# A change to a kernel

A Trainium2 kernel in raw Bass. Each change is traced through the code before it is run; then its result is given, and at the end why.

## The inputs

From the reference program:

~~~python
D_MODEL = 1024
BATCH = 1
SEQ = 256
DEPTH = 2
GRID_W = 64
CTX_LEN = 256
N_MIXERS = 3
D_FF = 4 * D_MODEL
DEEPNORM_ALPHA = (2 * DEPTH) ** 0.25
DEEPNORM_BETA = (8 * DEPTH) ** -0.25
LN_EPS = 1e-5
RMS_EPS = 1e-6
GLA_HEADS = 4
GLA_DK = D_MODEL // 2
GLA_DV = D_MODEL
GLA_HK = GLA_DK // GLA_HEADS
GLA_HV = GLA_DV // GLA_HEADS
GLA_RANK = 16
GLA_GATE_NORM = 16.0
GLA_CHUNK = 64
GLA_IN = 2 * GLA_DK + 2 * GLA_DV + 2 * GLA_RANK
SSD_DI = 2 * D_MODEL
SSD_HEADDIM = 64
SSD_HEADS = SSD_DI // SSD_HEADDIM
SSD_GROUPS = 8
SSD_REP = SSD_HEADS // SSD_GROUPS
SSD_STATE = 128
SSD_CONV = 5
SSD_CHUNK = 64
SSD_GN = SSD_GROUPS * SSD_STATE
SSD_CONV_DIM = SSD_DI + 2 * SSD_GN
SSD_IN = SSD_DI + SSD_CONV_DIM + 2 * SSD_HEADS
HY_ORDER = 2
HY_SHORT = 3
HY_EMB = 33
HY_FW = 64
HY_DECAY_TARGET = 1e-2
HY_FAST_DECAY = 0.3
HY_SLOW_DECAY = 1.5
HY_FILTER_GAIN = 0.05
HEAD_DIM = 64
N_SLOTS = D_MODEL // HEAD_DIM
CONV_CH = D_MODEL // 2
CONV_W = 3
NA_HEADS = N_SLOTS // 2
NA_ROWS = 8
def setup_inputs(seed=0):
    out = dict(first_inputs(seed))
    for name, value in second_inputs(seed + 1).items():
        if name != "x":
            out[name + "_2"] = value
    return out
def setup_inputs(seed=0):
    import zlib
    import numpy as np
    out = dict(_drawn_inputs(seed))
    spreads = {}
    factors = {'gla_b_a2': 3.145,
     'gla_norm': 6.79,
     'ssd_conv_b': 6.527,
     'ssd_d': 5.824,
     'ssd_norm': 6.71,
     'ev_q_g_2': 8.0,
     'ev_k_g_2': 8.0,
     'ev_rpb_2': 8.0,
     'od_cq_g_2': 8.0,
     'od_ck_g_2': 8.0,
     'od_sink_2': 8.0,
     'od_dq_g_2': 8.0,
     'od_dk_g_2': 8.0,
     'od_lam_q2_2': 8.0,
     'od_lam_k2_2': 8.0,
     'od_subln_g_2': 4.792}
    for name, (base, spread) in spreads.items():
        noise = np.random.default_rng([zlib.crc32(name.encode()), seed]).standard_normal(out[name].shape)
        drawn = base * np.exp(spread * noise) if base else spread * noise
        out[name] = jnp.asarray(drawn.astype(out[name].dtype))
    for name, factor in factors.items():
        out[name] = (out[name] * factor).astype(out[name].dtype)
    return out
~~~

## The kernel

This version passes the check below. Parts that the changes do not touch are left out, as marked.

~~~python
from contextlib import ExitStack
import itertools
import math
import numpy as np
import concourse.bass as bass
from concourse import mybir
F32 = mybir.dt.float32
ALU = mybir.AluOpType
ACT = mybir.ActivationFunctionType
AX = mybir.AxisListType
P = 128
EXP_LN = "natural_log_exp_and_others"
D = 1024
KD = D // P
LAT = 256
CTX = 256
TOK = LAT + CTX
# ... lines 18 to 20 left out
NBANK = 6
SLOTS = 4
SLOT = 4096
NEG = -1e30
ARENA = 23936
# ... lines 26 to 32 stand in the diff
    c[:, C_ID:C_ID + P] = np.eye(P)
    c[:, C_TRIF:C_TRIF + P] = i[:, None] <= i[None, :]
# ... lines 35 to 65 left out
class Signal:
    def __init__(self, sem):
        self.sem, self.made, self.seen = sem, 0, {}
# ... lines 69 to 71 left out
    def taken(self, who, n=1):
        self.seen[who] = self.seen.get(who, 0) + n
        return self.sem, self.seen[who]
    def passed(self, who, n=1):
        self.seen[who] = self.seen.get(who, 0) + n
class Chain:
    def __init__(self, eng, sem):
        self.eng, self.sem, self.n = eng, sem, 0
# ... lines 80 to 83 left out
    def wait(self, n=None):
        self.eng.wait_ge(self.sem, self.n if n is None else n)
class Banks:
    def __init__(self, banks, full, free):
        self.banks, self.full_sem, self.free_sem, self.base = banks, full, free, 0
        self.count = len(free)
# ... lines 90 to 96 left out
    def full(self, eng, i):
        eng.wait_ge(self.full_sem, self.base + i + 1)
        return self.banks[(self.base + i) % self.count]
    def freed(self, eng, i):
        g = self.base + i
        eng.wait_ge(self.free_sem[g % self.count], g // self.count + 1)
    def release(self, eng, i):
        eng.drain().then_inc(*self.free(i))
    def free(self, i):
        return self.free_sem[(self.base + i) % self.count], 1
class Weights:
    def __init__(self, slots, landed):
        self.slots, self.landed, self.plan, self.done = slots, landed, [], []
        self.dmas = [0] * SLOTS
    def block(self, pe, pieces, kt):
        n = len(self.plan)
        self.plan.append((pieces, kt))
        self.dmas[n % SLOTS] += len(pieces)
        pe.wait_ge(self.landed[n % SLOTS], 16 * self.dmas[n % SLOTS])
        return self.view(n)
# ... lines 117 to 120 left out
    def view(self, n):
        pieces, kt = self.plan[n]
        cols = sum(p.shape[-1] for p in pieces)
        return self.slots[n % SLOTS][:, 0:kt * cols].rearrange("p (k c) -> p k c", k=kt)
    def used(self, sem, count):
        self.done.append((sem, count))
class Ring:
    def __init__(self, landed):
        self.landed, self.dmas = landed, [0] * len(landed)
        self.plan, self.done, self.vacant, self.second_pass = [], [], {}, None
# ... lines 131 to 138 left out
    def block(self, pe, pieces, kt):
        n = len(self.plan)
        at = self.place(kt * sum(p.shape[-1] for p in pieces))
        self.plan.append((pieces, kt, at))
        self.dmas[n % len(self.landed)] += len(pieces)
        pe.wait_ge(self.landed[n % len(self.landed)], 16 * self.dmas[n % len(self.landed)])
        return self.view(n)
    def view(self, n):
        return self.plan[n][2][1].rearrange("p (k c) -> p k c", k=self.plan[n][1])
    def used(self, sem, count):
        self.done.append((sem, count))
    def overlapped(self, n):
        name, _, a, b = self.plan[n][2]
# ... lines 152 to 160 left out
def build(nc, I, out, stop=None):
    ctx = ExitStack()
    with ctx:
        def sb(name, shape):
            return ctx.enter_context(nc.sbuf_tensor(name, shape, F32))
        def sem(name):
            return ctx.enter_context(nc.semaphore(name))
# ... lines 168 to 172 left out
        arena = sb("arena", [P, ARENA])
# ... lines 174 to 180 left out
        banks_t = [ctx.enter_context(nc.psum_tensor(f"bank{i}", [P, 512], F32)) for i in range(NBANK)]
# ... lines 182 to 187 left out
        full_sem = sem("products")
        free_sem = [sem(f"bank_free{i}") for i in range(NBANK)]
        W = Weights(slots, [sem(f"weights_landed{i}") for i in range(SLOTS)])
        signals = {}
        BLOCKS = 11
        R = Ring([sem(f"rows_landed{i}") for i in range(BLOCKS)])
        def S(name):
            if name not in signals:
                signals[name] = Signal(sem(name))
            return signals[name]
# ... lines 198 to 204 left out
        rows, col = [], {}
# ... lines 206 to 229 left out
        NT = -(-NR // P)
# ... lines 231 to 277 left out
        ada_cols_bank, ada_rows_bank = banks_t[NBANK], banks_t[NBANK + 1]
# ... lines 279 to 428 left out
        even_guest = (rooms(arena_at(11264, D), arena_at(12288, D))[0:2] + rooms(arena_at(0, D))[0:1],
                      condition_rows(arena_at(21760, 2 * D), both_sides))
# ... lines 431 to 558 left out
        class Norm:
            def __init__(self, ln, m, q, T, snake, rms=False):
                self.ln, self.m, self.q, self.T, self.snake, self.rms = ln, m, q, T, snake, rms
                self.sides = 2 if T == TOK and not rms else 1
                self.products = 1 if ln is None else 2 + rms
                self.at, self.acc, self.sq = KD, n_acc, rl
            def tile(self, eng, B, k):
                B.freed(eng, k)
# ... lines 567 to 590 left out
            def dve_tile(self, dve, B, ch, k):
# ... lines 592 to 601 left out
                if k:
# ... lines 603 to 605 left out
                    dve.wait_ge(S("sq_used").sem, S("sq_used").made)
# ... lines 607 to 632 left out
            def root(self, act, ch, src, T, **kw):
                ch.wait(ch(act.activation(rstds[0][:, 0:T], src, ACT.Ln, **kw)))
                act.activation(rstds[0][:, 0:T], rstds[0][:, 0:T], ACT.Exp, scale=-0.5).then_inc(*S("root").given())
            def dve_end(self, dve, B, ch):
# ... lines 637 to 656 left out
                for k in range(KD):
# ... lines 658 to 661 left out
                    if self.sides == 2:
                        dve.wait_ge(S("normed").sem, S("normed").made)
# ... lines 664 to 668 left out
            def dve_rms(self, dve, ch, T):
                for k in range(KD):
                    dve.tensor_tensor(uT[:, k, 0:T], hT[:, k, 0:T], rstds[0][:, 0:T], ALU.mult)\
                       .then_inc(*S("normed").given())
                    if T == TOK:
                        dve.wait_ge(S("normed").sem, S("normed").made)
# ... lines 675 to 684 left out
            def act_end(self, act, B, ch):
# ... lines 686 to 695 left out
                if not self.rms:
                    self.act_modulate(act, hT)
                    act.wait_ge(S("u_lat").sem, S("u_lat").made)
# ... lines 699 to 718 left out
        def feature_major(pe, B, i, w, c0, x, kt, t0, t1, m=P, ready=None):
# ... lines 720 to 727 left out
        def first_features(pe, B, tiles, T):
            T = T if isinstance(T, tuple) else (T,) * len(tiles)
            both = max(T) == TOK
            banks = [B.empty(pe, i) for i, w, c0, m in tiles]
            for k in range(KD):
# ... lines 733 to 735 left out
                for (i, w, c0, m), bank, t in zip(tiles, banks, T):
# ... lines 737 to 739 left out
        def token_major(pe, B, i, w, c0, c1, x, kt, t):
            bank = B.empty(pe, i)
            for k in range(kt):
                ins = pe.matmul(bank[:, 0:c1 - c0], x[:, k, t * P:t * P + P], w[:, k, c0:c1], start=(k == 0),
                                stop=(k == kt - 1))
# ... lines 745 to 752 stand in the diff
                self.x, self.kt, self.m, self.q, self.T, self.snake = x, kt, m, q, T, snake
# ... lines 754 to 765 stand in the diff
                if self.norm:
                    self.norm.act_begin(act)
# ... lines 768 to 772 left out
            def dve(self, dve, B, ch):
                if self.norm:
                    self.norm.dve_begin(dve, ch)
                    self.norm.dve_ctx_sums(dve, ch)
                if self.gated:
# ... lines 778 to 783 stand in the diff
                    y = bank[:, 0:LAT]
                    if self.gated:
# ... lines 786 to 791 left out
                    elif self.snake:
# ... lines 793 to 803 left out
        class Tiles:
            def __init__(self, v):
                u, n = v.shape[1] // 2, v.shape[2] // 2
                self.u, self.n = u, n
                self.c11, self.c12 = v[:, 0:u, 0:n], v[:, 0:u, n:2 * n]
                self.c21, self.c22 = v[:, u:2 * u, 0:n], v[:, u:2 * u, n:2 * n]
                self.second = v[:, u:2 * u, :].rearrange("p u (s t) -> p u s t", s=2)
# ... lines 811 to 814 left out
        class Seven:
            ORDER = ("11", "12", "S1", "22", "S2", "S4", "S3")
            TOKENS = {"S1": 1, "22": 2, "S3": 1}
            def __init__(self, x, at, room=None):
                kt, T = x.shape[1], x.shape[2]
                h, n = kt // 2, T // 2
                room = room or h * n
                self.h, self.n = h, n
                self.x11, self.x12 = x[:, 0:h, 0:n], x[:, 0:h, n:T]
                self.x21, self.x22 = x[:, h:kt, 0:n], x[:, h:kt, n:T]
                self.t1, (self.t2, self.t3, self.t4) = self.x12, (arena_at(at + i * room, h, n) for i in range(3))
                self.right = {"11": self.x11, "12": self.x21, "S1": self.t1, "22": self.t4, "S2": self.t2, "S4": self.x22,
                              "S3": self.t3}
# ... lines 828 to 831 left out
            def token_sum(self, dve, step):
                made = S("token_sums")
                if step > 1:
                    dve.wait_ge(made.sem, made.made)
                out, a, b = {1: (self.t1, self.x12, self.x11), 2: (self.t2, self.x22, self.t1),
                             4: (self.t4, self.t2, self.x21), 3: (self.t3, self.t2, self.x11)}[step]
                dve.tensor_tensor(out, a, b, ALU.subtract).then_inc(*made.given())
# ... lines 839 to 858 left out
            def pool(pool, B, w, at):
                made = S("weight_sums")
                a11, a12, a21, a22 = Seven.blocks(w)
                c = a11.shape[2] // 2
                def halves_of(out, x, y, op):
                    pool.tensor_tensor(out[:, :, 0:c], x[:, :, 0:c], y[:, :, 0:c], op)
                    pool.tensor_tensor(out[:, :, c:2 * c], x[:, :, c:2 * c], y[:, :, c:2 * c], op)\
                        .then_inc(*made.given())
                halves_of(a21, a21, a22, ALU.add)
                B.full(pool, at("11"))
                pool.wait_ge(made.sem, made.made)
                halves_of(a11, a21, a11, ALU.subtract)
                B.full(pool, at("12"))
                pool.wait_ge(made.sem, made.made)
# ... lines 873 to 904 left out
        class Hidden(Stage):
# ... lines 906 to 918 left out
            def made(self, tiles):
                return S("hid_done").sem, self.quads_before + -(-tiles // 4)
            def pe_units(self, pe, B, columns):
                views = {}
                for i, (q, name) in enumerate(self.order):
# ... lines 924 to 930 left out
                    if name == "S3":
                        W.used(full_sem, B.base + i + 1)
# ... lines 933 to 946 left out
            def __init__(self, w1, T, guest=None, ctx=False):
                self.guest, self.ctx, self.w1 = guest, ctx, w1
                self.lay(T, 32, 8, 32 * T)
                self.products = 56 + (KD if ctx else 0)
# ... lines 951 to 990 left out
            def __init__(self, w1, w3, T, guest=None):
                self.guest = guest
                nf = w1.shape[1] // P
                self.w = (w1, w3)
                self.quad = [(c, min(4, nf - c)) for c in range(0, nf, 4)]
                self.lay(T, nf, 2 * len(self.quad), nf * T + 4 * T)
                self.other = arena_at(nf * T, 4, T)
                self.products = len(self.order)
# ... lines 999 to 1037 left out
            def __init__(self, w, src, m, q, norm, guest=None):
                self.w, self.src, self.m, self.q, self.norm, self.guest = w, src, m, q, norm, guest
                self.T, kt = src.T, src.hid.shape[1]
                cut = 2 * -(-kt // 4)
                self.chunks = [(0, cut), (cut, kt)]
                self.sevens = [Seven(src.hid[:, a:b, :], kt * self.T, cut // 2 * self.T // 2) for a, b in self.chunks]
                self.order = [(c, u, name) for c in range(2) for u in range(self.NU) for name in Seven.ORDER]
                self.index = {ev: i for i, ev in enumerate(self.order)}
                self.products = len(self.order) + norm.products
                self.blocks = []
                self.before = sum(2 * s.NU for s in down_stages)
                down_stages.append(self)
                norm.at, norm.tile = len(self.order), self.tile_done
                norm.acc = [arena_at(512 * i, TOK) for i in range(2)]
                norm.sq = [arena_at(1024 + 512 * i, TOK) for i in range(2)]
                self.out = halves[:, :, 0:self.T]
# ... lines 1054 to 1090 left out
            def add(self, dve, j, f, s, cols):
                return dve.scalar_tensor_tensor(out=hT[:, f, cols], in0=self.out[:, j, cols],
                                                scalar=self.m[:, 8 * self.q + f, s:s + 1], in1=hT[:, f, cols], op0=ALU.mult,
                                                op1=ALU.add)
# ... lines 1095 to 1166 left out
            def __init__(self, guest):
                self.guest = guest
# ... lines 1169 to 1246 left out
        class GlaScan(Stage):
# ... lines 1248 to 1251 left out
            def __init__(self):
                order = []
                for s in range(6):
                    order += [("score", s, 0), ("turn", s, 0), ("out", s, 0), ("out", s, 1), ("kv", s, 0), ("kv", s, 1)]
                    order += [("sum", s - 1, 0)] if s - 1 in self.gates else []
                order += [("score", 6, 0), ("score", 7, 0), ("out", 6, 0), ("out", 6, 1), ("out", 7, 0), ("out", 7, 1),
                          ("sum", 6, 0), ("sum", 7, 0)]
                self.order = order
                self.index = {ev: i for i, ev in enumerate(order)}
                self.products = len(order)
# ... lines 1262 to 1426 left out
            def dve(self, dve, B, ch):
                self.ends(dve, ch, 1)
                for s, (z, t, n) in enumerate(self.steps):
# ... lines 1430 to 1454 left out
                    for b in range(2 if n < 3 else 0):
                        i = self.index["kv", s, b]
                        bank = B.full(dve, i)
                        for j in range(2):
                            h = 2 * b + j
                            src = bank[:, j * 256:j * 256 + 256]
# ... lines 1461 to 1471 left out
        NG = 8
        s_z = arena_at(0, 16, LAT)
        s_y = arena_at(4096, 16, LAT)
# ... lines 1475 to 1490 left out
        s_el, s_lw = (s_tot[:, 256 * i:256 * i + 256].rearrange("p (t h) -> p t h", t=4) for i in range(2))
        s_square = [arena_at(11168 + 512 * i, 2, LAT) for i in range(2)]
# ... lines 1493 to 1503 stand in the diff
                order = [("project", 0, j) for j in range(4)] + [("dt", 0, 0), ("convolve", 0, 0), ("decay", 0, 0)]
                def order_has(kind, n):
                    return (kind, n, 0) in order
                z, gated, summed = gates(self.Z_START), 0, 0
# ... lines 1508 to 1510 left out
                for g in range(NG):
# ... lines 1512 to 1517 left out
                    order += [("silu", g, 3), ("turn", g, 2), ("turn", g, 3), ("decays", k0, 0), ("decays", k0 + 1, 0)]
                    order += [("turn", g, 0), ("turn", g, 1), ("products", k0, 0), ("products", k0 + 1, 0)]
                    order += [("state", k0, 0), ("decays", k0 + 2, 0), ("state", k0 + 1, 0), ("decays", k0 + 3, 0)]
                    order += [("sums", k0 + 4, 0), ("products", k0 + 2, 0), ("products", k0 + 3, 0), ("overlap", g, 0)]
                    order += [("sums", k0 + 5, 0), ("state", k0 + 2, 0), ("state", k0 + 3, 0)]
                    order += [("decays", k0 + 4, 0), ("decays", k0 + 5, 0)]
                    if g == NG - 1:
                        z = gates(self.Z_LAST)
                    for n in range(4, 8):
# ... lines 1527 to 1538 stand in the diff
                            order += [("gate", gated, 0)]
                            gated += 1
                        if n in (5, 7) and order_has("gate", summed):
                            order += [("total", summed, 0)]
# ... lines 1543 to 1548 stand in the diff
                    kind, k, _ = ev
                    count = dict(project=1, dt=1, cum=2, z=1, turn=1, overlap=1, sums=1).get(kind, 0)
                    if kind == "products":
# ... lines 1552 to 1557 left out
            def tile(self, g, j):
                return [2 * g, 2 * g + 1, 16 + g, 24 + g][j]
# ... lines 1560 to 1564 left out
            def pe(self, pe, B):
                w_in = I["ssd_w_in"][0]
                w = None
                for ev in self.order:
                    kind, k, j = ev
                    i = self.index.get(ev)
                    if kind == "project":
# ... lines 1572 to 1579 left out
                        if j == 3:
                            W.used(full_sem, B.base + i + 1)
                    if kind == "dt":
# ... lines 1583 to 1589 left out
                        W.used(full_sem, B.base + i + 1)
                    if kind == "z":
                        w_z = W.block(pe, [w_in[:, k * P:k * P + P]], KD)
                        feature_major(pe, B, i, w_z, 0, uT, KD, 0, LAT)
                        W.used(full_sem, B.base + i + 1)
# ... lines 1595 to 1626 left out
                    if kind == "products":
# ... lines 1628 to 1641 left out
                            i += 1
                        if n < 6:
# ... lines 1644 to 1649 stand in the diff
                            ins = pe.matmul(ada_cols_bank[:, 0:LAT], one, s_square[k % 2][:, f, :], start=(k == f == 0),
                                            stop=(k == NG - 1 and f == 1))
                        ins.then_inc(*S("gate_summed").given())
            def act(self, act, B, ch):
                ch.wait(ch(act.activation(alog[:, :], alog[:, :], ACT.Exp)))
                for ev in self.order:
# ... lines 1656 to 1698 left out
                    if kind == "gate":
# ... lines 1700 to 1706 left out
                        act.wait_ge(S("squares").sem, S("squares").made)
                        for f in (2 * k, 2 * k + 1):
                            act.activation(s_y[:, f, :], s_y[:, f, :], ACT.Copy, scale=vc("ssd_norm", f))\
                               .then_inc(*S("gated").given())
                act.wait_ge(*S("gate_summed").taken("act", 2))
                ch.wait(ch(act.activation(s_root, ada_cols_bank[:, 0:LAT], ACT.Ln, scale=1.0 / 2048, bias=eps_col[RMS_EPS])))
# ... lines 1713 to 1819 left out
        m_y = arena_at(0, KD, TOK)
# ... lines 1821 to 1846 left out
        class EvenProject(Stage):
            joined = True
            FLIPS = [(raw, first, heads, c) for raw, first, heads in m_braw for c in range(0, heads * 384, 512)]
            def __init__(self, guest):
                self.guest = guest
                order = [("q", j) for j in range(4)]
                for j in range(4):
                    order += [("k", j), ("sum", j)]
                for j in range(4):
                    order += [("b", j), ("sum", 4 + j)]
                for j in range(4):
                    order += [("c", j), ("flip", 2 * j), ("flip", 2 * j + 1)]
                order += [("u", j) for j in range(4)] + [("v", j) for j in range(4)]
                order = [ev for ev in order if ev[0] != "flip" or ev[1] < len(self.FLIPS)]
                self.order, self.index = order, {ev: i for i, ev in enumerate(order)}
                self.products = len(order)
            def head(self, n):
                return (m_q if n < 4 else m_k)[:, n % 4, :], "ev_q_g_2" if n < 4 else "ev_k_g_2"
            def pe(self, pe, B):
                S("rstd_used").passed("pe", 8)
                w_in, first = I["ev_w_in_2"][0], dict(b=0, c=512, u=1024, q=1536, k=2048, v=2560)
                for i, (kind, j) in enumerate(self.order):
# ... lines 1869 to 1877 left out
                    elif kind == "flip":
                        raw, _, heads, c = self.FLIPS[j]
                        if j == 0:
                            pe.wait_ge(S("moe_loads").sem, 16 * 16)
                        src = raw.rearrange("p h m c -> p (h m c)")[:, c:min(c + 512, heads * 384)]
# ... lines 1883 to 1887 left out
                    if kind in first and j == 3:
                        W.used(full_sem, B.base + i + 1)
            def act(self, act, B, ch):
                t = I["ev_rpb_2"]
                for b in range(2):
                    for raw, first, heads in m_braw:
                        for h in range(heads):
                            src = bass.AP(tensor=t.tensor, offset=(first + h) * 15 * 31 + (5 - b) * 31 + 15 - 63,
                                          ap=[[1, GRID], [31, 6], [1, GRID]])
                            act.dma_start(raw[64 * b:64 * b + 64, h, :, :], src).then_inc(S("moe_loads").sem, 16)
# ... lines 1898 to 1913 left out
            def dve(self, dve, B, ch):
                dve_link(ch, dve.memset(arena[:, 15872:15872 + 8 * (LAT + 2)], 0.0))
                for i, (kind, j) in enumerate(self.order):
# ... lines 1917 to 1919 left out
                    if kind in "qk":
                        x, _ = self.head(j if kind == "q" else 4 + j)
                        dve.tensor_copy(x, B.full(dve, i)[:, :]).then_inc(*S("head").given())
                        B.release(dve, i)
                    if kind == "sum":
                        x, gain = self.head(j)
# ... lines 1926 to 1936 left out
                    if kind == "u":
# ... lines 1938 to 1949 left out
                        dve_link(ch, dve.tensor_tensor(m_y[:, j, :], m_y[:, j, :], m_g[:, j, :], ALU.mult))
                    if kind == "v" and j % 2 == 0:
                        bank = B.full(dve, i)
                        dve.tensor_copy(m_v[:, j, 0:512], bank[:, :]).then_inc(*B.free(i))
        LAM_INIT = 0.8 - 0.6 * math.exp(-0.3)
# ... lines 1955 to 1975 stand in the diff
            def scored(self, n):
                if n >= len(self.items):
                    return []
                return [n] if not self.paired(n) else [] if n % 2 else [n, n + 1]
            def pair_pe(self, pe, B, n):
                its = self.items[n:n + 2]
                banks = [B.empty(pe, self.order["s", n + a, 0]) for a in range(2)]
# ... lines 1983 to 1990 left out
                for it, bank in zip(its, banks):
# ... lines 1992 to 1995 left out
            def stats(self, n, j):
                o = 12 * (n % 4) + 6 * j
# ... lines 1998 to 2003 stand in the diff
                        if n % 2 == 0:
                            self.pair_pe(pe, B, n)
                    elif kind == "s":
                        q, k = it["maps"][j]
                        pe.matmul(B.empty(pe, i)[:, 0:nk], q, k, start=True, stop=True).then_inc(full_sem, 1)
                    elif kind == "t":
# ... lines 2010 to 2016 left out
                    elif kind == "o":
                        B.freed(pe, self.order["t", n, 0])
                        bank = B.empty(pe, i)
                        w = it["v"][0].shape[1]
                        for t, v in enumerate(it["v"]):
                            ins = pe.matmul(bank[:, 0:w], m_pt[n % 2][:, t * P:t * P + P], v, start=(t == 0),
# ... lines 2023 to 2029 stand in the diff
                        for t, x in enumerate(src):
                            ins = pe.transpose(bank[:, t * P:t * P + P], x, ident)
                        ins.then_inc(full_sem, 1)
            def act(self, act, B, ch):
                N = len(self.items)
                for n in range(-self.ahead, N + 1):
# ... lines 2036 to 2061 left out
            def dve(self, dve, B, ch):
                N, (pr, before) = len(self.items), S("pr").taken("dve", 0)
                for n in range(-self.ahead, N + 2):
                    if n + self.ahead < N:
# ... lines 2066 to 2076 left out
                        if len(it["maps"]) == 2:
                            (den, _, rc, eps), (den1, _, rc1, _) = (self.stats(n + self.ahead, j)[2:6] for j in range(2))
                            s0, s1 = (self.score(n + self.ahead, j) for j in range(2))
                            dve.wait_ge(pr, before + self.maps[n + self.ahead])
# ... lines 2081 to 2085 left out
                    if 0 <= n - 1 < N:
# ... lines 2087 to 2095 left out
                                dve_link(ch, dve.tensor_tensor(den, den, es, ALU.add))
                            dve_link(ch, dve.reciprocal(rc, den))
# ... lines 2098 to 2104 stand in the diff
                            ins = dve.tensor_copy(dst, bank[:, 0:P * len(src)])
                        else:
                            ins = dve.tensor_scalar(dst, bank[:, 0:P * len(src)], gain, None, ALU.mult)
                        ins.then_inc(*B.free(i))
                S("pr").passed("dve", self.maps[-1])
        def even_attention():
            rows = m_o.rearrange("p (t c) -> p t c", t=4)
            items, turns = [], {}
            for f, t in itertools.product(range(4), range(4)):
                for h in (2 * f, 2 * f + 1):
                    r, lat = 64 * (h % 2), t < 2
                    ks = 0 if lat else LAT
                    items.append(dict(
                        maps=[(m_q[r:r + 64, f, t * P:t * P + P], m_k[r:r + 64, f, ks:TOK])], nk=TOK - ks, sink=None,
                        bias=m_bias[:, h, 2 - 2 * t:6 - 2 * t, :].rearrange("p m c -> p (m c)") if lat else None,
                        v=[m_v[:, j, h * 64:h * 64 + 64] for j in range(ks // P, 4)], sub=False,
# ... lines 2121 to 2127 stand in the diff
            items, turns, window, diff = [], {}, {}, {}
            for f, t in itertools.product(range(4), range(2)):
                for h in (2 * f, 2 * f + 1):
                    r = 64 * (h % 2)
                    window[h, t] = len(items)
                    items.append(dict(
                        maps=[(m_ql[r:r + 64, f, t * P:t * P + P], m_k[r:r + 64, h // 4, :])], nk=TOK, sink=h,
                        bias=late_const(C_SWA + t * LAT, LAT), sub=False,
                        v=[m_v[:, j, 64 * (h // 4):64 * (h // 4) + 64] for j in range(4)],
# ... lines 2137 to 2143 stand in the diff
                    maps=[(m_ql[64 * i:64 * i + 64, 4 + d, t * P:t * P + P], m_k[64 * i:64 * i + 64, 2 + d, :])
                          for i in range(2)], nk=TOK, sink=None, bias=None, sub=True,
# ... lines 2146 to 2152 stand in the diff
            def __init__(self):
                tiles = [("cq", j) for j in range(4)] + [("dq", j) for j in range(4)] + [("ck", 0)]
                tiles += [("cv", j) for j in range(4)] + [("dk", j) for j in range(4)] + [("dv", j) for j in range(4)]
                heads = [tile for tile in tiles if tile[0] in ("cq", "dq", "ck", "dk")]
                self.heads, order, sums, turns = heads, [], 0, 0
                for i, tile in enumerate(tiles):
                    order.append(tile)
                    if i >= 4 and sums < len(heads) and tiles.index(heads[sums]) < i:
# ... lines 2161 to 2185 left out
            def pe(self, pe, B):
                first = dict(cq=0, dq=512, ck=1024, dk=1280, dv=1792)
                for kind, j in self.order:
# ... lines 2189 to 2224 left out
                    if (kind, j) in (("cq", 3), ("dq", 3), ("cv", 3), ("dk", 3), ("dv", 3)):
                        W.used(full_sem, B.base + i + 1)
            def act(self, act, B, ch):
# ... lines 2228 to 2230 left out
                for kind, j in self.order:
# ... lines 2232 to 2234 left out
                    if kind == "square":
                        x, _, T = self.head(j)
# ... lines 2237 to 2244 left out
            def dve(self, dve, B, ch):
# ... lines 2246 to 2250 left out
                for kind, j in self.order:
                    i = self.index.get((kind, j))
                    if (kind, j) in self.heads:
                        x, _, T = self.head(self.heads.index((kind, j)))
# ... lines 2255 to 2290 left out
        class Router(Stage):
# ... lines 2292 to 2294 left out
            def pe(self, pe, B):
# ... lines 2296 to 2301 left out
                W.used(full_sem, B.base + self.LOGITS + 1)
# ... lines 2303 to 2407 left out
            def __init__(self, name, at, first, last):
                self.name, self.at, self.first, self.last = name, at, first, last
                self.shape = (P, I[name].shape[3])
# ... lines 2411 to 2415 left out
        class Experts(Stage):
            def __init__(self, n):
                self.n = n
                self.groups = [4] * NE if n else FIRST_GROUPS
                self.first = [32 * sum(self.groups[:at]) for at in range(NE + 1)]
                every = self.first[NE]
                self.joined = n == 0
                self.x = arena_at(5120 if n else 18304, KD, every)
                self.sel = arena_at(18304 if n else 2048, 2, every)
                self.selg = arena_at(20352 if n else 2048 + 2 * every, 2, every)
                order = [("gather", half_, k) for half_ in range(2) for k in range(KD)] + [("slots", 0, i) for i in range(4)]
                for e in range(NE):
                    order += [("hidden", e, i) for i in range(2 * self.groups[e])]
                    if e:
                        order += [("scatter", e - 1, i) for i in range(4)]
                    order += [("output", e, i) for i in range(self.groups[e])]
                order += [("scatter", NE - 1, i) for i in range(4)]
                self.order = order
                self.index = {ev: i for i, ev in enumerate(order)}
                self.products = len(order)
# ... lines 2436 to 2480 left out
            def output_pe(self, pe, B, e):
# ... lines 2482 to 2484 left out
                for a, b in QCUTS:
# ... lines 2486 to 2493 left out
                    if b < QT:
                        ins.then_inc(*used.given())
                        R.used(used.sem, used.made)
                    else:
                        R.used(B.full_sem, B.base + self.index["output", e, self.groups[e] - 1] + 1)
# ... lines 2499 to 2509 left out
            def pe(self, pe, B):
# ... lines 2511 to 2516 left out
                if self.n == 0:
                    R.vacant["arena"] = [(B.full_sem, B.base + self.index["slots", 0, 3] + 1)]
# ... lines 2519 to 2533 left out
            def act(self, act, B, ch):
                self.gather_act(act, B, 0)
                self.gather_act(act, B, 1)
                if self.n:
                    act.wait_ge(*S("hid_turned").taken("act", FIRST_GROUPS[-1]))
# ... lines 2539 to 2612 left out
        class Store(Stage):
            products = 4
# ... lines 2615 to 2632 left out
        M = mods
# ... lines 2634 to 2640 left out
        ada01, ada10, ada11 = six(0, 1, (0, 1)), six(1, 0, range(6)), six(1, 1, (0, 1))
        even_places = [3, 3] + [4] + [p + d for p in (6, 8, 10, 12, 14, 16, 18, 20, 23, 26) for d in (0, 1)] + [28]
        stages = [Start(), Modulate()]
        stages += [GlaProject(AdaGuest(six(0, 0, range(6))[2:], early, early_guest)), GlaScan(),
                   Residual(I["gla_w_out"][0], y8, KD, M[0], 2, TOK, True, norm=Norm(0, M[0], 3, TOK, False),
                            ready=lambda pe, k: k % 4 == 0 and pe.wait_ge(S("gla_y").sem, 7 + k // 4))]
        hid = HiddenRelu2(I["ffn_w1"][0], TOK, AdaGuest(ada01[0:4], spread(5, 52, 32), hidden_guest))
# ... lines 2648 to 2669 stand in the diff
        stages += [Experts(n) for n in range(2)]
        if stop is not None:
            stages, loop_at = stages[:mark[stop]], None
        STAGE_NAMES[:] = [type(s).__name__ for s in stages] + ["Store"]
# ... lines 2674 to 2676 left out
        block = ctx.enter_context(nc.Block())
# ... lines 2678 to 2684 left out
        def run(name, eng, ch):
            B, own = Banks(banks_t, full_sem, free_sem), Banks(banks_t, expert_full, expert_free)
            barriers = [0]
            def stage(n, st):
# ... lines 2689 to 2694 left out
                banks = own if isinstance(st, Experts) else B
# ... lines 2696 to 2710 left out
        def _(pe):
            run("pe", pe, None)
        @block.scalar
        def _(act):
            run("act", act, Chain(act, chain_sem["act"]))
        @block.vector
        def _(dve):
            run("dve", dve, Chain(dve, chain_sem["dve"]))
        @block.gpsimd
        def _(pool):
# ... lines 2721 to 2730 left out
        def _(sync):
            def stream():
                for n, (pieces, kt) in enumerate(W.plan):
                    if n >= SLOTS:
                        sync.wait_ge(*W.done[n - SLOTS])
                    v = W.view(n)
                    at = 0
                    for piece in pieces:
                        c = piece.shape[-1]
                        sync.dma_start(v[:, :, at:at + c], piece.rearrange("(k p) c -> p k c", p=P))\
                            .then_inc(W.landed[n % SLOTS], 16)
                        at += c
            def stream_experts(blocks):
                sync.wait_ge(S("ranked").sem, 1)
                chosen = {}
                for n in blocks:
                    pieces, kt, _ = R.plan[n]
# ... lines 2748 to 2750 left out
                    for piece in pieces:
                        if piece.at not in chosen:
                            chosen[piece.at] = sync.value_load(experts_at[0:1, piece.at:piece.at + 1], min_val=0, max_val=NE - 1)
                        src, c = piece.source(chosen[piece.at]), piece.shape[-1]
                        sync.dma_start(v[0:src.shape[0], :, at:at + c], src).then_inc(R.landed[n % BLOCKS], 16)
# ... lines 2756 to 2787 left out
~~~

## The check

Each version is built for the chip and then run in the instruction-level simulator with its race detector on. The run must end, and the outputs must be finite and agree with the reference within bounds. A version can fail by a data race, a semaphore race, a deadlock, NaN or inf, wrong values, a read of memory that it has not written, or a refusal by the build. The simulator fills memory that was never written with NaN and refuses most reads of bytes that still belong to an earlier tile.

## Change 1, to the kernel above

~~~diff
--- before.py
+++ after.py
@@ -26,7 +26,7 @@
 C_ID, C_TRIF, C_TRIB, C_ONE, C_HALF, C_COL, C_FLIP, C_IOTA, C_RANK, C_CAP = 0, 128, 256, 384, 512, 640, 704, 832, 960, 968
 C_KEPT = 976
 C_ROT, C_DUP, C_SWA, C_COS, C_SIN, C_END = 976, 1104, 1360, 1872, 2128, 2384
-RANKS, FIRST_GROUPS = (0, 4, 2, 5, 1, 6, 3, 7), (4, 2, 3, 2, 4, 2, 3, 2)
+RANKS, FIRST_GROUPS = (4, 0, 5, 2, 6, 1, 7, 3), (2, 4, 2, 3, 2, 4, 1, 3)
 def constants():
     c = np.zeros((P, C_END), np.float32)
     i = np.arange(P)
@@ -745,8 +745,8 @@
             ins.then_inc(full_sem, 1)
         class Residual(Stage):
             products = KD
-            def __init__(self, w, x, kt, m, q, T, snake, norm=None, gated=False, ready=None):
-                self.norm, self.gated = norm, gated
+            def __init__(self, w, x, kt, m, q, T, snake, norm=None, gated=False, ready=None, begun=None):
+                self.norm, self.gated, self.begun = norm, gated, begun
                 self.ready = ready or (lambda pe, k: pe.wait_ge(*S("gated").taken("pe")))
                 self.joined = gated or ready is not None
                 self.products = KD + (norm.products if norm else 0)
@@ -754,12 +754,19 @@
                 self.per = min(4, SLOT // (kt * P))
                 self.w = w
             def pe(self, pe, B):
+                begun = 0
+                if self.begun:
+                    if self.gated:
+                        pe.wait_ge(*S("gated").taken("pe", 2))
+                    self.begun.finish(pe, B)
+                    begun = self.begun.n
                 for c in range(0, KD, self.per):
-                    w = W.block(pe, [self.w[:, c * P:(c + self.per) * P]], self.kt)
-                    for j in range(self.per):
+                    w = W.block(pe, [self.w[:, c * P:(c + self.per) * P]], self.kt) if c or not begun else self.begun.block
+                    for j in range(max(begun - c, 0), self.per):
                         ready = self.ready if self.joined and c == j == 0 else None
                         feature_major(pe, B, c + j, w, j * P, self.x, self.kt, 0, self.T, ready=ready)
-                    W.used(full_sem, B.base + c + self.per)
+                    if max(begun - c, 0) < self.per:
+                        W.used(full_sem, B.base + c + self.per)
                 if self.norm:
                     self.norm.pe(pe, B)
             def act(self, act, B, ch):
@@ -778,6 +785,8 @@
                     dve.wait_ge(*S("root").taken("dve"))
                 for k in range(KD):
                     bank = B.full(dve, k)
+                    if self.begun and k < self.begun.n:
+                        bank = self.begun.tile(k)
                     def add(h, y, s):
                         return dve.scalar_tensor_tensor(out=h, in0=y, scalar=self.m[:, 8 * self.q + k, s:s + 1], in1=h,
                                                         op0=ALU.mult, op1=ALU.add)
@@ -1493,11 +1502,33 @@
         s_add = [arena_at(12192 + LAT * i, LAT) for i in range(2)]
         s_t1, s_t2 = (halves[:, 1, 256 * i:256 * i + 256].rearrange("p (t h) -> p t h", t=4) for i in range(2))
         s_root = rstds[1][:, 0:LAT]
+        class Begun:
+            def __init__(self, w, x, kt, n, per, banks, each):
+                self.w, self.x, self.kt, self.n, self.per, self.banks, self.each = w, x, kt, n, per, banks, each
+                self.T, self.k = x.shape[2], [0] * n
+            def tile(self, j):
+                return self.banks[j // self.each][:, j % self.each * self.T:j % self.each * self.T + self.T]
+            def add(self, pe, tiles, k1):
+                if not any(self.k):
+                    self.block = W.block(pe, [self.w[:, 0:self.per * P]], self.kt)
+                for j in tiles:
+                    for k in range(self.k[j], k1):
+                        ins = pe.matmul(self.tile(j), self.block[:, k, j * P:j * P + P], self.x[:, k, :],
+                                        start=(j % self.each == k == 0),
+                                        stop=(j % self.each == self.each - 1 and k == self.kt - 1))
+                    self.k[j] = k1
+                return ins
+            def finish(self, pe, B):
+                for b in range(0, self.n, self.each):
+                    self.add(pe, range(b, b + self.each), self.kt).then_inc(full_sem, self.each)
+                if self.n == self.per:
+                    W.used(full_sem, B.base + self.n)
         class Ssd(Stage):
             joined = True
             steps = [(0, 2), (1, 3), (0, 3), (1, 2), (0, 0), (1, 1), (0, 1), (1, 0)]
             Z_START, Z_TURN, Z_LAST = 2, (2, 2, 2, 2, 2, 2, 0, 2), 0
-            def __init__(self):
+            def __init__(self, begun):
+                self.begun = begun
                 zs = iter(range(16))
                 def gates(n):
                     return [next(zs) for _ in range(n)]
@@ -1527,12 +1558,16 @@
                         k = k0 + n
                         if g + 1 < NG:
                             order += [("project", g + 1, n - 4)]
+                        elif n == 4:
+                            order += [("begin", 0, 0)]
                         elif n - 4 < len(z):
                             order += [("z", z[n - 4], 0)]
                         order += [("products", k, 0)]
                         if n > 4 and g + 1 < NG:
                             order += [("convolve", g + 1, n - 5)]
                         order += [("state", k, 0)]
+                        if (g, n) == (NG - 1, 5):
+                            order += [("begin", 1, 0)]
                         if n < 6:
                             order += [("spread", k + 2, 0), ("sums", k + 2, 0), ("decays", k + 2, 0)]
                         if n in (4, 6) and gated < g and ("zsilu", 2 * gated + 1, 0) in order:
@@ -1543,6 +1578,7 @@
                             summed += 1
                 order += [("zsilu", i, 0) for i in z]
                 for n in range(summed, NG):
+                    order += [("begin", 2, 0)] * (n == NG - 1)
                     order += [("gate", n, 0)] * (n >= gated) + [("total", n, 0)]
                 self.order, self.index, i = order, {}, 0
                 for ev in order:
@@ -1644,6 +1680,11 @@
                             bank = B.empty(pe, i)
                             pe.matmul(bank[:, 0:256], s_xb[:, g % 2, t * 384 + 256:t * 384 + 384], s_xw[k % 2][:, :, :],
                                       start=True, stop=True).then_inc(full_sem, 1)
+                    if kind == "begin":
+                        tiles, k1 = (((0,), 12), ((1,), 12), ((0, 1), 14))[k]
+                        if k != 1:
+                            pe.wait_ge(*S("gated").taken("pe", k1 if k == 0 else 2))
+                        self.begun.add(pe, tiles, k1)
                     if kind == "total":
                         pe.wait_ge(*S("squares").taken("pe"))
                         for f in range(2):
@@ -1955,21 +1996,35 @@
         lam_t = small[:, 60:61]
         sub_gain = small[:, 61:62]
         class Attention(Stage):
-            def __init__(self, items, turns, ahead):
+            def __init__(self, items, turns, ahead, begun, fill):
+                self.begun, self.fill = begun, fill
                 self.items, self.turns, self.ahead = items, turns, ahead
                 self.maps = list(itertools.accumulate(len(it["maps"]) for it in items))
                 N, order = len(items), []
                 for n in range(-ahead, N + 2):
                     for m in self.scored(n + ahead):
                         order += [("s", m, j) for j in range(len(items[m]["maps"]))]
+                    if n in fill:
+                        order += [("begin", n, 0)]
                     if 0 <= n < N:
                         order += [("t", n, 0)]
                     if 0 <= n - 1 < N:
                         order += [("o", n - 1, 0)]
                     if n - 2 in turns:
                         order += [("f", n - 2, 0)]
-                self.order = {key: i for i, key in enumerate(order)}
-                self.products = len(order)
+                self.order, i = {}, 0
+                for key in order:
+                    self.order[key] = i
+                    i += key[0] != "begin"
+                self.products = i
+            def fill_pe(self, pe, B, n):
+                tiles, k1 = self.fill[n]
+                if k1 > 4:
+                    turn = sorted(m for m in self.turns if self.turned_tile(m) == k1 - 1)[0]
+                    B.freed(pe, self.order["f", turn, 0])
+                self.begun.add(pe, tiles, k1)
+            def turned_tile(self, m):
+                return self.turns[m][4]
             def paired(self, n):
                 first = n - n % 2
                 return all(len(it["maps"]) == 1 for it in self.items[first:first + 2])
@@ -1998,6 +2053,9 @@
                 return [small[:, o + x:o + x + 1] for x in range(6)]
             def pe(self, pe, B):
                 for (kind, n, j), i in self.order.items():
+                    if kind == "begin":
+                        self.fill_pe(pe, B, n)
+                        continue
                     it = self.items[n]
                     nk = it["nk"]
                     if kind == "s" and self.paired(n):
@@ -2023,7 +2081,7 @@
                                             stop=(t == len(it["v"]) - 1))
                         ins.then_inc(full_sem, 1)
                     else:
-                        dst, src, gain, made = self.turns[n]
+                        dst, src, gain, made, _ = self.turns[n]
                         for m in made:
                             B.freed(pe, self.order["o", m, 0])
                         bank = B.empty(pe, i)
@@ -2098,7 +2156,7 @@
                         bank = B.full(dve, i)
                         dve.tensor_scalar(it["o"], bank[:, 0:w], rc, None, ALU.mult).then_inc(*B.free(i))
                     if n - 2 in self.turns:
-                        dst, src, gain, made = self.turns[n - 2]
+                        dst, src, gain, made, _ = self.turns[n - 2]
                         i = self.order["f", n - 2, 0]
                         bank = B.full(dve, i)
                         if gain is None:
@@ -2121,7 +2179,7 @@
                         o=rows[:, t, h * 64:h * 64 + 64]))
                 if t == 3:
                     n = len(items)
-                    turns[n - 1] = (m_y[:, 4 + f, :], [rows[:, t, f * P:f * P + P] for t in range(4)], None, range(n - 8, n))
+                    turns[n - 1] = (m_y[:, 4 + f, :], [rows[:, t, f * P:f * P + P] for t in range(4)], None, range(n - 8, n), 4 + f)
             return items, turns
         def odd_attention():
             rows = m_o.rearrange("p (t c) -> p t c", t=2)
@@ -2137,7 +2195,7 @@
                         o=rows[:, t, h * 64:h * 64 + 64]))
                 if t:
                     turns[len(items) - 1] = (m_y[:, f, 0:LAT], [rows[:, t, f * P:f * P + P] for t in range(2)], None,
-                                             [window[x, t] for x in (h - 1, h) for t in range(2)])
+                                             [window[x, t] for x in (h - 1, h) for t in range(2)], f)
             for d, t in itertools.product(range(4), range(2)):
                 diff[d, t] = len(items)
                 items.append(dict(
@@ -2146,7 +2204,7 @@
                     v=[m_v[:, j, P + d * P:P + d * P + P] for j in range(4)], o=rows[:, t, 512 + d * P:512 + d * P + P]))
                 if t:
                     turns[len(items) - 1] = (m_y[:, 4 + d, 0:LAT], [rows[:, t, 512 + d * P:512 + d * P + P] for t in range(2)],
-                                             sub_gain, [diff[d, t] for t in range(2)])
+                                             sub_gain, [diff[d, t] for t in range(2)], 4 + d)
             return items, turns
         class OddProject(Stage):
             joined = True
@@ -2648,22 +2706,32 @@
         stages += [hid, Down(I["ffn_w2"][0], hid, M[0], 5, Norm(8, M[1], 0, TOK, True),
                              AdaGuest(ada01[4:6] + ada10[0:2], spread(4, 50, 32), down_guest))]
         mark = {"b1l0": len(stages)}
-        stages += [Ssd(), Residual(I["ssd_w_out"][0], s_y, 16, M[1], 2, LAT, True, norm=Norm(16, M[1], 3, LAT, False),
-                                   gated=True)]
+        pair_banks = [ada_cols_bank, ada_rows_bank]
+        begun = Begun(I["ssd_w_out"][0], s_y, 16, 2, 2, [ada_rows_bank], 2)
+        even_begun = Begun(I["ev_w_out_2"][0], m_y, KD, 2, 4, pair_banks, 1)
+        odd_begun = Begun(I["od_w_out_2"][0], m_y[:, :, 0:LAT], KD, 4, 4, pair_banks, 2)
+        even_fill = {2 * i + 2: ((i // 4,), i % 4 + 1) for i in range(8)}
+        even_fill.update({18 + 2 * i: ((i % 2,), 5 + i // 2) for i in range(6)})
+        odd_fill = {16: ((0,), 4), 17: ((1,), 4), 18: ((2,), 4), 19: ((3,), 4), 20: ((0, 1), 5), 21: ((2, 3), 5),
+                    22: ((0, 1), 6), 23: ((2, 3), 6), 24: (range(4), 7)}
+        stages += [Ssd(begun), Residual(I["ssd_w_out"][0], s_y, 16, M[1], 2, LAT, True, norm=Norm(16, M[1], 3, LAT, False),
+                                        gated=True, begun=begun)]
         mark["b1l1m"] = len(stages)
         hid = HiddenRelu2(I["ffn_w1"][1], LAT, ctx=True)
         stages += [hid, Down(I["ffn_w2"][1], hid, M[1], 5, Norm(24, M[2], 0, LAT, False, True))]
         mark["b1"] = len(stages)
-        stages += [EvenProject(AdaGuest(ada10[2:5], even_places, even_guest)), Attention(*even_attention(), 2),
-                   Residual(I["ev_w_out_2"][0], m_y, KD, M[2], 2, TOK, False, norm=Norm(None, M[2], 3, TOK, False))]
+        stages += [EvenProject(AdaGuest(ada10[2:5], even_places, even_guest)), Attention(*even_attention(), 2, even_begun, even_fill),
+                   Residual(I["ev_w_out_2"][0], m_y, KD, M[2], 2, TOK, False, norm=Norm(None, M[2], 3, TOK, False),
+                            begun=even_begun)]
         mark["b2l0m"] = len(stages)
         hid = HiddenSwiglu(I["ffn_w1_2"][0], I["ffn_w3_2"][0], TOK,
                            AdaGuest(ada10[5:6] + ada11[0:5], spread(5, 78, 48), late_guest))
         stages += [hid, Down(I["ffn_w2_2"][0], hid, M[2], 5, Norm(None, M[3], 0, TOK, False),
                              AdaGuest(ada11[5:6], spread(5, 48, 8), down_guest))]
         mark["b2l0"] = len(stages)
-        stages += [OddProject(), Attention(*odd_attention(), 2),
-                   Residual(I["od_w_out_2"][0], m_y, KD, M[3], 2, LAT, False, norm=Norm(None, M[3], 3, LAT, False))]
+        stages += [OddProject(), Attention(*odd_attention(), 2, odd_begun, odd_fill),
+                   Residual(I["od_w_out_2"][0], m_y, KD, M[3], 2, LAT, False, norm=Norm(None, M[3], 3, LAT, False),
+                            begun=odd_begun)]
         mark["b2l1m"] = len(stages)
         stages += [Router()]
         loop_at = len(stages) + 1
~~~

### Trace

1. Hunks in diff order.
 - `RANKS, FIRST_GROUPS`: expert order and group counts; `every`, arena rooms `x`, `sel`, `selg`.
 - `Residual`: new `begun`; `pe` finishes early tiles, alters `W.block`/`W.used`; `full_sem`, `gated`.
 - `Residual.dve`: bank replaced by `begun.tile(k)`.
 - `Begun`: matmuls into `ada_cols_bank`/`ada_rows_bank`, weight block from `W`.
 - `Ssd`: events `("begin",0..2)`, waits on `gated`.
 - `Attention`: `fill`, `fill_pe`, product numbering without "begin"; fifth field in `turns`.
 - Stage list: three `Begun` objects, `even_fill`, `odd_fill`.

2. Groups. The old sum is 22, `every` 704; the new sum is 2+4+2+3+2+4+1+3 = 21, `every` 672. `x` spans 18304 + 8*672 = 23680, below 23936 floats. `sel` and `selg` shrink alike. `hid_turned` takes `FIRST_GROUPS[-1]`, now 3, consistent with the tuple. Whether the overflow pass covers a capacity of 32 for rank 7 is in left-out lines.

3. Weight slots in `Ssd`. `W.done[n]` must match `W.plan[n]`. Could a "z" block be taken and used between begin 0 and `finish`? `Z_LAST` is 0, so `z = gates(0)` is empty in group 7, and no project follows `g + 1 < NG`. The begun block is the last in the plan there. In `Residual`, per = min(4, 4096//2048) = 2, n = 2: at c=0 the range is `range(2, 2)`, `2 < 2` is false, and `finish` has already recorded `B.base + 2`. One record per block. For even, per 4 and n 2: j runs 2, 3 and the loop records base+4. For odd, n = per = 4: `finish` records. All three stay aligned.

4. `gated` counts. Begin 0 takes 12, begin 2 takes 2, `finish` takes 2: 16, against 8 gates of 2. Are gates 0..5 ahead of begin 0 in the common order? The condition `gated < g` allows gate g-1 in group g, so gate 5 comes in group 6; begin 0 is in group 7. `summed` cannot reach 8, since gate 7 lies only in the tail loop, so begin 2 is emitted at n=7, after gate 6. Begin 1 reads k 0..11, already covered. No cycle appears here.

5. PSUM bits. `start=(j % self.each == k == 0)`: in the Ssd case tile 0 starts the bank at k=0, and tile 1, columns 256..511, has no start. The Trainium skill's PSUM page says `first_mm` clears the bits over the whole bank, and a later matmul overwrites where clear. Tile 0 starts first and once, so tile 1 overwrites and then adds. In odd, tiles 0 and 2 each start their own bank. With each = 1, both even tiles start their own banks. Sums are sound.

6. Rotation counts. `finish` increments `full_sem` by `each`, so 2, 1+1 and 2+2 match the first products of each Residual. `B.full(dve, k)` waits for the same numbers; at each=2 product 0 is counted only together with product 1, and base+1 is then met. The two ada banks lie outside the rotation of 6. `self.order` in `Attention` now skips "begin", so product numbers stay dense.

7. `even_fill`. Trips n=2..16 take k1 1..4 of tiles 0 then 1; `m_y[:, 0..3]` is written by `EvenProject`'s "u" branch, so no turn is needed. n=18, 20: k1=5, turn 7, whose "f" is emitted at n=9, ahead. n=22, 24: turn 15, f at 17. n=26, 28: turn 23, f at 25. `B.freed` waits for each copy by the vector engine. Closed.

8. `odd_fill`. Here `m_y[:, f, 0:LAT]` for f=0..3 is a turn destination inside the attention itself. Items per f are 4, so `turns` holds 3, 7, 11, 15 for tiles 0..3 and 17, 19, 21, 23 for 4..7. "f" of turn m is emitted at n = m+2, thus turn 15 at n=17, after that trip's "begin". Does `fill_pe` wait for it? `if k1 > 4:` skips every wait for `16: ((0,), 4)` through `19: ((3,), 4)`.

9. n=16 and n=17: PE multiplies k=0..3 of tiles 0 and 1. `m_y[:, 3, :]` is read before the transpose of turn 15 has been issued on PE. The later DVE copy waits for that transpose's `full_sem`, so the read comes first and takes whatever older contents lie in the arena. These k are never redone: `self.k[j] = k1`. Tiles 0 and 1 of the product are therefore wrong.

10. n=18: tile 2 reads `m_y[:, 3, :]` after the transpose "f" 15 is issued at n=17, while DVE executes `dve.tensor_copy(dst, ...)` into it. Does any PE wait between cover that copy? Products in order: s19/0, s19/1, t17, o16, f15, s20/0, s20/1, then begin 18. With six banks, s20/0 reuses the bank of o15 and s20/1 that of s19/0; neither is f15. DVE handles s19's work at the head of its trip 17 and f15 at its end, so those frees do not imply the copy. `W.block` is taken only at n=16. `B.empty` is unprinted, but bank reuse demands no more. The PE read and DVE write are unordered.

11. n=19: s21/1 reuses the bank of f15, so tile 3 is ordered behind the copy. n=20: k1=5 waits for turn 17, f at 19. n=22 waits for turn 19, f at 21; n=24 for turn 21, f at 23. `finish` for k=7 comes in a `Residual` with `joined` False; the barrier lines are left out, as for the old code's ready-less start there.

12. Ranking: the unordered PE read against the DVE write of `m_y[:, 3, 0:256]` at begin 18 exists on every schedule by the semaphores, and would be reported during the run. The stale reads at begin 16 and 17 would give wrong finite values, visible only at the final comparison. The forecast is a data race.

Verdict before the run: it fails with a data race (chance of passing: 5 in 100).

### Result

The version failed with a data race.

~~~text
RaceCondition: Single-core race (core 0)
WRITE(arena) without proper synchronization with prior op READ(arena) which is PE instruction #5554, but this WRITE is only synchronized with PE instructions through #5548.
Prior Instruction I-7442 :  PE Matmult out=[dt.float32@bank_pair_set+512:[[1024, 128], [1, 256]]] in=[dt.float32@arena_set+1536:[[23936, 128], [1, 256]], dt.float32@slot_set+14080:[[16384, 128], [1, 128]]] start_tensor_calc=False stop_tensor_calc=False tile_size=(128, 128) tile_position=(0, 0) 
Current Instruction I-22335 : DVE TensorCopy wait:S[products]>=955 out=[dt.float32@arena_set+1536:[[23936, 128], [1, 256]]] in=[dt.float32@bank0_set:[[512, 128], [1, 256]]]  update:S[bank_free0]++1
~~~

## Trying a fix

Step 10 found this. PE #5554 is tile 2, k=3 of begin 18, reading arena+1536, `m_y[:, 3, 0:LAT]`; #5548 ends turn 15's transpose, whose copy is I-22335. `fill_pe` must wait for that copy, and begins 16 and 17 must stop at k1=3 (steps 8, 9).

~~~diff
--- before.py
+++ after.py
@@ -2020,7 +2020,7 @@
             def fill_pe(self, pe, B, n):
                 tiles, k1 = self.fill[n]
-                if k1 > 4:
-                    turn = sorted(m for m in self.turns if self.turned_tile(m) == k1 - 1)[0]
-                    B.freed(pe, self.order["f", turn, 0])
+                for turn in self.turns:
+                    if self.turned_tile(turn) == k1 - 1:
+                        B.freed(pe, self.order["f", turn, 0])
                 self.begun.add(pe, tiles, k1)
             def turned_tile(self, m):
@@ -2713,5 +2713,5 @@
         even_fill = {2 * i + 2: ((i // 4,), i % 4 + 1) for i in range(8)}
         even_fill.update({18 + 2 * i: ((i % 2,), 5 + i // 2) for i in range(6)})
-        odd_fill = {16: ((0,), 4), 17: ((1,), 4), 18: ((2,), 4), 19: ((3,), 4), 20: ((0, 1), 5), 21: ((2, 3), 5),
+        odd_fill = {16: ((0,), 3), 17: ((1,), 3), 18: ((2,), 4), 19: ((3,), 4), 20: ((0, 1), 5), 21: ((2, 3), 5),
                     22: ((0, 1), 6), 23: ((2, 3), 6), 24: (range(4), 7)}
         stages += [Ssd(begun), Residual(I["ssd_w_out"][0], s_y, 16, M[1], 2, LAT, True, norm=Norm(16, M[1], 3, LAT, False),
~~~

Begins 16 and 17 wait for turn 11, emitted at n=13; begins 18 and 19 wait for turn 15, emitted at n=17. Begin 20 supplies k=3 and k=4 of tiles 0 and 1. Even begins with k1 up to 4 match no turn. Every wait follows its transpose, with the lag begin 20 already has, so deadlock is unlikely. The remaining risk is the smaller `FIRST_GROUPS` and the left-out expert lines, which this race may have hidden. Chance of passing: 82 in 100.

The patched version passed the check.

The run confirms that the two hunks together pass in the simulator; the patched version was not run on a chip, and neither hunk was tested alone. The patch cures the fault. The matmuls stay in the attention stage; of them, k=3 of tiles 0 and 1 moves to begin 20. "with the lag begin 20 already has" holds for begin 18 alone: begins 16, 17 and 19 wait three, four and two trips after the "f" of their turn. Begins 16 and 17 name turn 11 alone; the copies of turns 3, 7 and 11 are also ordered before them by bank reuse, since at least six products follow each "f" before begin 16.

## Why change 1 failed

The deciding rule is the message's: a read and a write of the same bytes on two engines need a semaphore order in one direction or the other. A second rule is the code's: `self.k[j] = k1` marks a k as done, so a product taken from stale data is never redone.

Before the change the attention stage ran no matmul on `m_y`; the matmuls that read the turned tiles were those of the following `Residual`, likely behind the stage barrier in the left-out lines.

A chip could get wrong values from the race, since the Trainium skill's overview says engines are unsynchronized. Tiles 0 and 1 read stale k=3 whatever the timing: those reads are ordered against the copy, but before it, where the product needs them after it.

The trace in hindsight. The forecast of the trace was right. Step 10 decided it, and its recount of the bank reuse holds, as does that of step 11. Step 7 names the "u" writer for k 0 to 3 but no wait; step 4's order of gates and step 6's use of the two ada banks rest partly on left-out lines, as does step 2's capacity. The patched version keeps those parts and passes, which settles them for this run of the simulator, on the paths that it took. The stale reads of steps 8 and 9, a second fault that the race came before, are absent there: begins 16 and 17 stop before k=3. The `finish` of k=7 still has no wait of its own in the attention cases and rests on the start of `Residual`, as step 11 says.

To carry over. When matmuls are moved early into a stage that still produces their operand, list for each early trip the tiles read, and check that a wait, direct or through other waits, puts the write of each tile before the read, and that any work of the reading engine on which that write depends is issued before the wait; a threshold such as `k1 > 4` may suit one user of the class and not the other.
